# A change to a kernel

A Trainium2 kernel in Tile. Each change is traced through the code before it is run; then its result is given, and at the end why.

## The inputs

From the reference program:

~~~python
D_MODEL = 1024
BATCH = 1
SEQ = 256
DEPTH = 2
CHUNK = 64
EPS = 1e-6
LRU_WIDTH = D_MODEL
LRU_BLOCKS = 16
LRU_BLOCK_DIM = LRU_WIDTH // LRU_BLOCKS
LRU_CONV = 4
LRU_C = 8.0
RET_QK_DIM = 256
RET_V_DIM = 512
RET_HEADS = D_MODEL // RET_QK_DIM
RET_QK = RET_HEADS * RET_QK_DIM
RET_V = RET_HEADS * RET_V_DIM
ROPE_BASE = 10000.0
SC_WIDTH = D_MODEL
SC_CONV = 3
D_FF = 2816
SPLIT_SIZES = (LRU_WIDTH, LRU_WIDTH, RET_QK, RET_QK, RET_V, RET_V,
               SC_WIDTH, SC_WIDTH, SC_WIDTH, 3 * D_MODEL)
MIX_IN = sum(SPLIT_SIZES)
DEPTH_2 = 1
HEAD_DIM = 64
N_HEADS_A = 8
N_KV_A = 2
GROUP_A = N_HEADS_A // N_KV_A
WINDOW_A = 128
N_HEADS_B = 8
DILATED_PATTERNS = ((128, 1), (512, 4), (2048, 16))
WIDTH_A = N_HEADS_A * HEAD_DIM
WIDTH_B = N_HEADS_B * HEAD_DIM
D_MIX = WIDTH_A + WIDTH_B
KV_WIDTH_A = N_KV_A * HEAD_DIM
D_IN_PROJ = WIDTH_A + 2 * KV_WIDTH_A + 3 * WIDTH_B
N_BIAS_HEADS = N_HEADS_A + N_HEADS_B
NUM_BUCKETS = 32
MAX_DISTANCE = 1024
D_FF_2 = 4 * D_MODEL
def setup_inputs(seed=0):
    out = dict(first_inputs(seed))
    for name, value in second_inputs(seed + 1).items():
        if name != "x":
            out[name + "_2"] = value
    return out
def setup_inputs(seed=0):
    import zlib
    import numpy as np
    out = dict(_drawn_inputs(seed))
    spreads = {}
    factors = {'lru_b_a': 8.0,
     'lru_b_x': 8.0,
     'ffn2_pre_g': 3.499,
     'ffn2_post_g': 4.916,
     'g_pre_mix_2': 3.913,
     'sink_a_2': 8.0,
     'g_out_a_2': 33.301,
     'g_out_b_2': 34.359,
     'g_post_mix_2': 17.157,
     'g_pre_mlp_2': 20.73,
     'g_post_mlp_2': 26.655,
     'b_ple_gate_2': 38.738,
     'g_post_ple_2': 36.418}
    for name, (base, spread) in spreads.items():
        noise = np.random.default_rng([zlib.crc32(name.encode()), seed]).standard_normal(out[name].shape)
        drawn = base * np.exp(spread * noise) if base else spread * noise
        out[name] = __import__('jax').numpy.asarray(drawn.astype(out[name].dtype))
    for name, factor in factors.items():
        out[name] = (out[name] * factor).astype(out[name].dtype)
    return out
~~~

## The kernel

This version passes the check below.

~~~python
import math
from contextlib import ExitStack
import numpy as np
import concourse.bass as bass
import concourse.tile as tile
from concourse import mybir
from concourse._compat import with_exitstack
from concourse.masks import make_identity
F32 = mybir.dt.float32
F32R = mybir.dt.float32r
I32 = mybir.dt.int32
AF = mybir.ActivationFunctionType
ALU = mybir.AluOpType
AX = mybir.AxisListType
P = 128
D = 1024
S = 256
L = 2
DFF = 2816
EPS = 1e-6
NG = 334
NEG = -1e30
CONV = 2
WR = 6
WG = 8
WL0 = 6
WL1 = 7
WS0 = 8
WS1 = 12
NRAW = 3
NW = 5
NGN = 3
NB4 = 12
NB2 = 6
WH = 6
WU = 9
WM = 12
WT = 6
GAINS = (
    ["ffn1_pre_g", "ffn1_post_g", "mix_pre_g", "mix_post_g", "ffn2_pre_g", "ffn2_post_g"],
    ["g_pre_mix_2", "g_post_mix_2", "g_pre_mlp_2", "g_post_mlp_2", "g_post_ple_2", "b_ple_gate_2"],
)
GROW = {}
for _l in range(L):
    for _n in GAINS[0]:
        GROW[_n, _l] = len(GROW)
for _n in GAINS[1]:
    GROW[_n, 0] = len(GROW)
GROW["g_out_2", 0] = len(GROW)
@with_exitstack
def build(ctx: ExitStack, tc: tile.TileContext, a: dict, plan: list, stop=None):
    nc = tc.nc
    V, A, G, T = nc.vector, nc.scalar, nc.gpsimd, nc.tensor
    def pool(name, bufs, **kw):
        return ctx.enter_context(tc.tile_pool(name=name, bufs=bufs, **kw))
    const = pool("const", 1)
    rawp = pool("raw", NRAW)
    wp = pool("w", NW)
    gp = pool("g", NGN)
    b4p = pool("b4", NB4)
    b2p = pool("b2", NB2)
    sm = pool("sm", 6)
    psO = pool("pso", 2, space=bass.MemoryType.PSUM)
    psC = pool("psc", 2, space=bass.MemoryType.PSUM)
    psT = pool("pst", 2, space=bass.MemoryType.PSUM)
    dram = pool("dram", 1, space=bass.MemoryType.DRAM)
    ident = const.tile([P, P], F32, name="ident")
    make_identity(nc, ident)
    mhalf = const.tile([P, 1], F32, name="mhalf")
    G.memset(mhalf, -0.5)
    junk = const.tile([P, D], mybir.dt.bfloat16, name="junk")
    x = [const.tile([P, D], F32, name=f"x{t}") for t in range(2)]
    uh = [const.tile([P, 8, P], F32R, name=f"uh{t}") for t in range(2)]
    ul = [const.tile([P, 8, P], F32R, name=f"ul{t}") for t in range(2)]
    r2 = [None, None]
    count = [0]
    pend = []
    tail = [None]
    def b4(name, dt=F32):
        return b4p.tile([P, D], dt, tag="b4", name=name)
    def b2(name, dt=F32):
        return b2p.tile([P, 512], dt, tag="b2", name=name)
    def small(name, n=1):
        return sm.tile([P, n], F32, tag=f"sm{n}", name=name)
    def tpbank(name="tp"):
        return psT.tile([P, 512], F32, tag="tp", name=name)
    def convert(wh, wl, raw, sl):
        A.copy(wh[:, sl], raw[:, sl])
        V.tensor_tensor(wl[:, sl], raw[:, sl], wh[:, sl].bitcast(F32), ALU.subtract)
    def load(rec, parts):
        gi = len(plan)
        plan.append(rec)
        raw = rawp.tile([P, 2048], F32, tag="raw", name=f"raw{gi}")
        wh = wp.tile([P, 2048], F32R, tag="wh", name=f"wh{gi}")
        wl = wp.tile([P, 2048], F32R, tag="wl", name=f"wl{gi}")
        step = 2048 // parts
        for h in range(0, 2048, step):
            tail[0] = nc.sync.dma_start(raw[:, h:h + step], a["wts"][gi, :, h:h + step])
        return raw, wh, wl
    def fetch(dst, src):
        with tc.issue_after(tail[0].ins if hasattr(tail[0], "ins") else tail[0]):
            nc.sync.dma_start(dst, src)
    ready = {}
    def grp(*rec):
        n = rec[-1]
        if rec in ready:
            raw, wh, wl = ready.pop(rec)
        else:
            raw, wh, wl = load(rec, 1)
            step = 2048 // CONV
            for h in range(0, 2048, step):
                convert(wh, wl, raw, slice(h, h + step))
        return wh.rearrange("p (k n) -> p k n", n=n), wl.rearrange("p (k n) -> p k n", n=n)
    def mm3(ps, xh, xl, wh, wl, first, last):
        T.matmul(ps, xh, wh, start=first, stop=False)
        T.matmul(ps, xh, wl, start=False, stop=False)
        T.matmul(ps, xl, wh, start=False, stop=last)
        count[0] += 1
        while pend and pend[0][0] <= count[0]:
            pend.pop(0)[1]()
    def later(n, fn):
        due = count[0] + n
        i = len(pend)
        while i and pend[i - 1][0] > due:
            i -= 1
        pend.insert(i, (due, fn))
    def flush():
        while pend:
            pend.pop(0)[1]()
    def gain(name, l=0):
        g = gp.tile([P, D], F32, tag="gain", name=f"gain_{name}_{l}")
        fetch(g, a["gains"][GROW[name, l]].partition_broadcast(P))
        return g
    def rstd(src, mul, n):
        ss = small("ss")
        A.activation(junk[:, :n], src, AF.Square, accum_out=ss)
        return inv_rms(ss, mul, n)
    def inv_rms(ss, mul, n):
        ms = small("ms")
        G.tensor_scalar(ms, ss, mul / n, mul * EPS, ALU.mult, ALU.add)
        r = small("r")
        G.tensor_tensor(r, ms, mhalf, ALU.pow)
        return r
    def split(hi, lo, src):
        A.copy(hi, src)
        V.tensor_tensor(lo, src, hi.bitcast(F32), ALU.subtract)
    def transp(src, n, cb, wait=0):
        def bank(b):
            m = min(4, n - b)
            tp = tpbank().rearrange("p (j n) -> p j n", n=P)
            for j in range(m):
                T.transpose(tp[:, j, :], src[:, (b + j) * P:(b + j + 1) * P], ident)
            cb(b, m, tp[:, :m, :])
        for b in range(0, n, 4):
            if wait:
                later(wait + b // 4, lambda b=b: bank(b))
            else:
                bank(b)
    def tr_split(hi, lo, src, n, wait=0):
        transp(src, n, lambda b, m, tp: split(hi[:, b:b + m, :], lo[:, b:b + m, :], tp), wait)
    def pre_boundary(gpost, gpre):
        xg = []
        for t in range(2):
            g = b4(f"xg{t}")
            V.tensor_tensor(g, x[t], gpre, ALU.mult)
            xg.append(g)
        V.tensor_tensor(gpre, gpre, gpost, ALU.mult)
        return xg, gpre
    def boundary(t, o, gpost, mul, pre, wait=0):
        if pre is not None:
            xg, gg = pre
            u = b4(f"u{t}")
            V.tensor_tensor(u, o, gg, ALU.mult)
        t1 = b4(f"t1_{t}")
        V.tensor_tensor(t1, o, gpost, ALU.mult)
        r = rstd(o, mul, D)
        if pre is not None:
            V.scalar_tensor_tensor(u, u, r, xg[t], ALU.mult, ALU.add)
            tr_split(uh[t], ul[t], u, 8, wait)
        V.scalar_tensor_tensor(x[t], t1, r, x[t], ALU.mult, ALU.add)
        if pre is not None:
            r2[t] = rstd(x[t], 1.0, D)
    def win(name, l, c0, n=512):
        kn = 2048 // n
        return [grp(name, l, k, kn, c0, n) for k in range(0, 8, kn)]
    def wout(name, l, k0, nk):
        return [grp(name, l, k, 2, 0, D) for k in range(k0, k0 + nk, 2)]
    def proj(gs, t, n=512, n0=0, nn=None):
        nn = n if nn is None else nn
        ps = psC.tile([P, 512], F32, tag="c", name="c")[:, :nn]
        kn = 2048 // n
        for k in range(8):
            wh, wl = gs[k // kn]
            sl = slice(n0, n0 + nn)
            mm3(ps, uh[t][:, k, :], ul[t][:, k, :], wh[:, k % kn, sl], wl[:, k % kn, sl], k == 0, k == 7)
        return ps
    def new_o():
        return [psO.tile([P, D], F32, tag="o", name=f"o{t}") for t in range(2)]
    def acc_out(o, gs, xh, xl, first, last):
        for gi, (wh, wl) in enumerate(gs):
            for j in range(2):
                k = 2 * gi + j
                for n in range(2):
                    sl = slice(n * 512, n * 512 + 512)
                    mm3(o[:, sl], xh[:, k, :], xl[:, k, :], wh[:, j, sl], wl[:, j, sl],
                        first and k == 0, last and k == 2 * len(gs) - 1)
    def hl(name):
        hh = b4(name + "h", F32R).rearrange("p (t k n) -> p t k n", t=2, n=P)
        ll = b4(name + "l", F32R).rearrange("p (t k n) -> p t k n", t=2, n=P)
        return hh, ll
    def ffn(l, w, gpost, gpre):
        o = new_o()
        hs = {}
        widths = [512] * 5 + [256]
        def gate(c, t, gs, sil):
            n = widths[c]
            ps = proj(gs, t, n)
            sil[t] = b2("sil")[:, :n]
            A.activation(sil[t], ps, AF.Silu, scale=r2[t])
        def up(c, t, gs, sil):
            n = widths[c]
            ps = proj(gs, t, n)
            V.scalar_tensor_tensor(sil[t], ps, r2[t], sil[t], ALU.mult, ALU.mult)
            tr_split(hs[c][0][:, t], hs[c][1][:, t], sil[t], n // P, WH)
        def out(c, gs, t):
            acc_out(o[t], gs, hs[c][0][:, t], hs[c][1][:, t], c == 0, c == 5)
        def wo(c):
            return wout(w + "_w_out", l, c * 4, widths[c] // P)
        for c in range(6):
            n = widths[c]
            hs[c] = hl(f"h{c}")
            sil = [None, None]
            g_gs = win(w + "_w_in", l, c * 512, n)
            if c == 0:
                gate(c, 0, g_gs, sil)
                u_gs = win(w + "_w_in", l, DFF + c * 512, n)
                up(c, 0, u_gs, sil)
                gate(c, 1, g_gs, sil)
                up(c, 1, u_gs, sil)
            else:
                for t in range(2):
                    gate(c, t, g_gs, sil)
                u_gs = win(w + "_w_in", l, DFF + c * 512, n)
                for t in range(2):
                    up(c, t, u_gs, sil)
            if c >= 2:
                gs = wo(c - 2)
                for t in range(2):
                    out(c - 2, gs, t)
        g4, g5 = wo(4), wo(5)
        gpo = gain(*gpost)
        pre = pre_boundary(gpo, gain(*gpre))
        for t in range(2):
            out(4, g4, t)
            out(5, g5, t)
            boundary(t, o[t], gpo, 4.0, pre, WU)
    cst = const.tile([P, L, 12, 8], F32, name="cst")
    CW, CB, BA, BX, LAM, SW = 0, 4, 5, 6, 7, 8
    cos = const.tile([P, 2, P], F32, name="cos")
    sin = const.tile([P, 2, P], F32, name="sin")
    nsp = const.tile([P, L, 8], F32, name="nsp")
    psp = const.tile([P, L, 8], F32, name="psp")
    def prep():
        fetch(cst, a["cst"])
        posi = const.tile([P, 2], I32, name="posi")
        fetch(posi, a["positions"])
        posf = const.tile([P, 2], F32, name="posf")
        V.tensor_copy(posf, posi)
        ang = b2("ang")[:, :256].rearrange("p (t f) -> p t f", f=P)
        invf = b2("invf")[:, :P]
        fetch(invf, a["invf"].partition_broadcast(P))
        for t in range(2):
            V.tensor_scalar(ang[:, t, :], invf, posf[:, t:t + 1], None, ALU.mult)
        kk = b2("kk").rearrange("p (a t f) -> p a t f", a=2, f=P)
        kh, kl = kk[:, 0], kk[:, 1]
        magic = 12582912.0
        V.tensor_scalar(kl, ang, 1.0 / (2 * math.pi), magic, ALU.mult, ALU.add)
        V.tensor_scalar(kl, kl, magic, None, ALU.subtract)
        V.tensor_scalar(kh, kl, 1.0 / 2048.0, magic, ALU.mult, ALU.add)
        V.tensor_scalar(kh, kh, magic, 2048.0, ALU.subtract, ALU.mult)
        V.tensor_tensor(kl, kl, kh, ALU.subtract)
        rest = 2 * math.pi
        for i in range(4):
            e = math.floor(math.log2(rest))
            q = 2.0 ** (e - 11)
            c = math.floor(rest / q) * q
            rest -= c
            for k in (kh, kl):
                V.scalar_tensor_tensor(ang, k, -c, ang, ALU.mult, ALU.add)
        lim = 3.1415925
        V.tensor_scalar(ang, ang, lim, -lim, ALU.min, ALU.max)
        A.activation(sin, ang, AF.Sin)
        A.activation(ang, ang, AF.Abs)
        hpi = const.tile([P, 1], F32, name="hpi")
        G.memset(hpi, math.pi / 2)
        A.activation(cos, ang, AF.Sin, bias=hpi, scale=-1.0)
        lam = cst[:, :, LAM, :]
        e = const.tile([P, L, 8], F32, name="lse")
        z = const.tile([P, L, 8], F32, name="lsz")
        z2 = const.tile([P, L, 8], F32, name="lsz2")
        A.activation(e, lam, AF.Abs)
        A.activation(e, e, AF.Exp, scale=-1.0)
        V.tensor_scalar(z, e, 2.0, None, ALU.add)
        V.reciprocal(z, z)
        V.tensor_tensor(z, z, e, ALU.mult)
        V.tensor_tensor(z2, z, z, ALU.mult)
        V.memset(e, 1.0 / 17.0)
        for n in (15, 13, 11, 9, 7, 5, 3, 1):
            V.tensor_tensor(e, e, z2, ALU.mult)
            V.tensor_scalar(e, e, 1.0 / n, None, ALU.add)
        V.tensor_tensor(e, e, z, ALU.mult)
        V.tensor_scalar(z, lam, -1.0, 0.0, ALU.mult, ALU.max)
        V.scalar_tensor_tensor(e, e, 2.0, z, ALU.mult, ALU.add)
        V.tensor_scalar(psp, e, 8.0, None, ALU.mult)
        V.tensor_scalar(nsp, e, -8.0, None, ALU.mult)
    def mixer(l, gpost, gpre):
        W = "w_mix_in"
        def chunk_tok(c0, n, cb):
            gs = [win(W, l, c0 + 512 * c) for c in range(n)]
            for t in range(2):
                for c in range(n):
                    cb(c, t, proj(gs[c], t))
        def chunks(c0, n, cb):
            for c in range(n):
                gs = win(W, l, c0 + 512 * c)
                for t in range(2):
                    cb(c, t, proj(gs, t))
        def ch(tile_):
            return tile_.rearrange("p (k s) -> p k s", s=S)
        def to_ch(dst, tmp, t):
            def cb(b, m, tp):
                A.copy(dst[:, b:b + m, t * P:(t + 1) * P], tp)
            transp(tmp, 4, cb, WT)
        xa = [None, None]
        def xa_cb(c, t, ps):
            if xa[c] is None:
                xa[c] = ch(b4(f"xa{c}"))
            tmp = b2("xat")
            A.activation(tmp, ps, AF.Copy, scale=r2[t])
            to_ch(xa[c], tmp, t)
        wab = gp.tile([P, 2, 8, 64], F32, tag="gain", name="wab")
        fetch(wab, a["wab"][l])
        chunk_tok(0, 2, xa_cb)
        def col(row, k):
            return cst[:, l, row, k:k + 1]
        lru = []
        ya = [None, None]
        def lru_half(c):
            xt = xa[c]
            xc = ch(b4(f"xc{c}"))
            for j in range(4):
                k = 4 * c + j
                A.activation(xc[:, j, :], xt[:, j, :], AF.Identity, bias=col(CB, k), scale=col(CW + 3, k))
                for s in range(1, 4):
                    V.scalar_tensor_tensor(xc[:, j, s:], xt[:, j, :S - s], col(CW + 3 - s, k), xc[:, j, s:],
                                           ALU.mult, ALU.add)
            rr, ii = ch(b4(f"rr{c}")), ch(b4(f"ii{c}"))
            for g, (dst, brow) in enumerate(((rr, BA), (ii, BX))):
                for j0 in range(0, 4, 2):
                    ps = tpbank().rearrange("p (j s) -> p j s", s=S)
                    for j in range(2):
                        for b in (0, 64):
                            T.matmul(ps[b:b + 64, j, :], wab[b:b + 64, g, 4 * c + j0 + j, :], xc[b:b + 64, j0 + j, :],
                                     start=True, stop=True)
                    for j in range(2):
                        A.activation(dst[:, j0 + j, :], ps[:, j, :], AF.Sigmoid, bias=col(brow, 4 * c + j0 + j))
            V.tensor_tensor(ii, ii, xc, ALU.mult)
            aa, tt = ch(b4(f"aa{c}")), ch(b4(f"tt{c}"))
            for j in range(4):
                k = 4 * c + j
                A.activation(aa[:, j, :], rr[:, j, :], AF.Exp, scale=nsp[:, l, k:k + 1])
                A.activation(tt[:, j, :], rr[:, j, :], AF.Tanh, scale=psp[:, l, k:k + 1])
            V.tensor_tensor(rr, aa, aa, ALU.mult)
            V.scalar_tensor_tensor(tt, rr, 1.0, tt, ALU.add, ALU.mult)
            A.activation(tt, tt, AF.Sqrt)
            V.tensor_tensor(tt, tt, ii, ALU.mult)
            V.memset(aa[:, :, 0:1], 0.0)
            V.tensor_tensor_scan(rr.rearrange("p k s -> p (k s)"), aa.rearrange("p k s -> p (k s)"),
                                 tt.rearrange("p k s -> p (k s)"), 0.0, ALU.mult, ALU.add)
            V.tensor_tensor(rr, rr, ya[c], ALU.mult)
            h, lo = ch(b4(f"lh{c}", F32R)), ch(b4(f"ll{c}", F32R))
            split(h, lo, rr)
            lru.append((h, lo))
        def ya_cb(c, t, ps):
            if ya[c] is None:
                ya[c] = ch(b4(f"ya{c}"))
            tmp = b2("yat")
            A.activation(tmp, ps, AF.Gelu_apprx_tanh, scale=r2[t])
            to_ch(ya[c], tmp, t)
        chunks(1024, 2, ya_cb)
        later(WL0, lambda: lru_half(0))
        later(WL1, lambda: lru_half(1))
        pt = [None, None]
        for c in range(2):
            scs = [None, None]
            gs = win(W, l, 9216 + 512 * c)
            for t in range(2):
                scs[t] = b2("scs")
                A.activation(scs[t], proj(gs, t), AF.Copy, scale=r2[t])
            pt[c] = ch(b4(f"pt{c}"))
            gs = win(W, l, 10240 + 512 * c)
            for t in range(2):
                V.scalar_tensor_tensor(scs[t], proj(gs, t), r2[t], scs[t], ALU.mult, ALU.mult)
                to_ch(pt[c], scs[t], t)
        sco = []
        for c in range(2):
            z = ch(b4(f"z{c}"))
            for j in range(4):
                k = 4 * c + j
                A.activation(z[:, j, :], pt[c][:, j, :], AF.Copy, scale=col(SW + 2, k))
                for s in range(1, 3):
                    V.scalar_tensor_tensor(z[:, j, s:], pt[c][:, j, :S - s], col(SW + 2 - s, k), z[:, j, s:],
                                           ALU.mult, ALU.add)
            gs = win(W, l, 8192 + 512 * c)
            h, lo = ch(b4(f"sh{c}", F32R)), ch(b4(f"sl{c}", F32R))
            for t in range(2):
                tmp = b2("sbt")
                A.activation(tmp, proj(gs, t), AF.Copy, scale=r2[t])
                def cb(b, m, tp, z=z, h=h, lo=lo, sl=slice(t * P, (t + 1) * P)):
                    V.tensor_tensor(z[:, :, sl], tp, z[:, :, sl], ALU.mult)
                    split(h[:, :, sl], lo[:, :, sl], z[:, :, sl])
                transp(tmp, 4, cb, WT)
            sco.append((h, lo))
        acc = [None, None]
        def branch(name, parts):
            o = new_o()
            for c in range(2):
                gs = wout(name, l, 4 * c, 4)
                for t in range(2):
                    sl = slice(t * P, (t + 1) * P)
                    acc_out(o[t], gs, parts[c][0][:, :, sl], parts[c][1][:, :, sl], c == 0, c == 1)
            return o
        def gate_first(o):
            def cb(c, t, ps):
                if acc[t] is None:
                    acc[t] = b4(f"acc{t}")
                sg = b2("sg")
                A.activation(sg, ps, AF.Sigmoid, scale=r2[t])
                sl = slice(512 * c, 512 * c + 512)
                V.tensor_tensor(acc[t][:, sl], o[t][:, sl], sg, ALU.mult)
            return cb
        def gate_add(o):
            def cb(c, t, ps):
                sg = b2("sg")
                A.activation(sg, ps, AF.Sigmoid, scale=r2[t])
                sl = slice(512 * c, 512 * c + 512)
                V.tensor_tensor(sg, o[t][:, sl], sg, ALU.mult)
                V.tensor_tensor(acc[t][:, sl], acc[t][:, sl], sg, ALU.add)
            return cb
        o = branch("w_lru_out", lru)
        chunks(11264, 2, gate_first(o))
        o = branch("w_sc_out", sco)
        chunks(13312, 2, gate_add(o))
        qT, kT = [None, None], [None, None]
        def rope_cb(dst):
            def cb(c, t, ps):
                if dst[c] is None:
                    dst[c] = ch(b4("qkh", F32R)), ch(b4("qkl", F32R))
                pv = ps.rearrange("p (e f) -> p e f", f=P)
                av, bv = b2("ra"), b2("rb")
                cb_ = cos[:, t:t + 1, :].to_broadcast([P, 4, P])
                sb_ = sin[:, t:t + 1, :].to_broadcast([P, 4, P])
                V.scalar_tensor_tensor(av.rearrange("p (e f) -> p e f", f=P), pv, r2[t], cb_, ALU.mult, ALU.mult)
                V.scalar_tensor_tensor(bv.rearrange("p (e f) -> p e f", f=P), pv, r2[t], sb_, ALU.mult, ALU.mult)
                a4 = av.rearrange("p (h e f) -> p h e f", e=2, f=P)
                b4_ = bv.rearrange("p (h e f) -> p h e f", e=2, f=P)
                V.tensor_tensor(a4[:, :, 0, :], a4[:, :, 0, :], b4_[:, :, 1, :], ALU.subtract)
                V.tensor_tensor(a4[:, :, 1, :], a4[:, :, 1, :], b4_[:, :, 0, :], ALU.add)
                sl = slice(t * P, (t + 1) * P)
                transp(av, 4, lambda b, m, tp: split(dst[c][0][:, :, sl], dst[c][1][:, :, sl], tp), WT)
            return cb
        dec = []
        for h2 in range(2):
            d = gp.tile([P, 2, 384], F32, tag="gain", name=f"dec{h2}")
            fetch(d, a["dec"][:, 2 * h2:2 * h2 + 2, :])
            dec.append(d)
        chunks(2048, 2, rope_cb(qT))
        chunks(3072, 2, rope_cb(kT))
        sc = []
        def scores(h2):
            st = b4(f"s{h2}")[:, :768].rearrange("p (h n) -> p h n", n=384)
            for hh in range(2):
                ps = tpbank("sp")
                for jt, (c0, i0) in enumerate(((0, 0), (256, P))):
                    for e in range(2):
                        for p_, (i, j) in enumerate(((0, 0), (0, 1), (1, 0))):
                            T.matmul(ps[:, c0:c0 + S - i0], kT[h2][i][:, 2 * hh + e, jt * P:(jt + 1) * P],
                                     qT[h2][j][:, 2 * hh + e, i0:], start=e + p_ == 0, stop=e == 1 and p_ == 2)
                V.tensor_tensor(st[:, hh, :], ps[:, :384], dec[h2][:, hh, :], ALU.mult)
            sc.append(st)
        later(WS0, lambda: scores(0))
        later(WS1, lambda: scores(1))
        vv = {}
        def v_cb(c, t, ps):
            if c % 2 == 0:
                vv[t, c // 2] = [b4("v", F32R).rearrange("p (h n) -> p h n", n=512) for _ in range(2)]
            vh, vl = [v[:, c % 2, :] for v in vv[t, c // 2]]
            A.activation(vh, ps, AF.Copy, scale=r2[t])
            V.scalar_tensor_tensor(vl, ps, r2[t], vh.bitcast(F32), ALU.mult, ALU.subtract)
        def v_pair(h2):
            chunks(4096 + 1024 * h2, 2, lambda c, t, ps: v_cb(c + 2 * h2, t, ps))
        rets = []
        def ret_head(h):
            rh, rl = hl(f"ret{h}")
            gs = win(W, l, 6144 + 512 * h)
            st = [b2("st", F32R)[:, :384] for _ in range(2)]
            split(st[0], st[1], sc[h // 2][:, h % 2, :])
            for t in range(2):
                sg = b2("sg")
                A.activation(sg, proj(gs, t), AF.Silu, scale=r2[t])
                ps = tpbank("av")
                prods = [(st[i][:, (j + t) * P:(j + t + 1) * P], vv[j, h // 2][k][:, h % 2, :])
                         for j in range(t + 1) for i, k in ((0, 0), (0, 1), (1, 0))]
                for n, (lhs, rhs) in enumerate(prods):
                    T.matmul(ps, lhs, rhs, start=n == 0, stop=n == len(prods) - 1)
                r = rstd(ps, 1.0, 512)
                V.scalar_tensor_tensor(sg, ps, r, sg, ALU.mult, ALU.mult)
                tr_split(rh[:, t], rl[:, t], sg, 4, WR)
            rets.append((rh, rl))
        o = new_o()
        def ret_out(h):
            gs = wout("w_ret_out", l, 4 * h, 4)
            for t in range(2):
                acc_out(o[t], gs, rets[h][0][:, t], rets[h][1][:, t], h == 0, h == 3)
        v_pair(0)
        ret_head(0)
        ret_head(1)
        ret_out(0)
        v_pair(1)
        ret_head(2)
        ret_out(1)
        ret_head(3)
        ret_out(2)
        ret_out(3)
        mix = [None, None]
        cbg = gate_add(o)
        def gb_cb(c, t, ps):
            if mix[t] is None:
                mix[t] = (b4(f"mh{t}", F32R).rearrange("p (k n) -> p k n", n=P),
                          b4(f"ml{t}", F32R).rearrange("p (k n) -> p k n", n=P))
            cbg(c, t, ps)
            tr_split(mix[t][0][:, 4 * c:4 * c + 4, :], mix[t][1][:, 4 * c:4 * c + 4, :],
                     acc[t][:, 512 * c:512 * c + 512], 4, WG)
        chunk_tok(12288, 2, gb_cb)
        gs = wout("w_mix_out", l, 0, 8)
        gpo = gain(*gpost)
        pre = pre_boundary(gpo, gain(*gpre))
        o = new_o()
        for t in range(2):
            acc_out(o[t], gs, mix[t][0], mix[t][1], True, True)
            boundary(t, o[t], gpo, 1.0, pre, WM)
    class Done(Exception):
        pass
    def mark(name):
        if stop == name:
            raise Done
    def bias_prep():
        tab = const.tile([33, 16], F32, name="tab")
        fetch(tab[:32, :], a["rel_bias_table_2"])
        V.memset(tab[32:33, :], 1.0)
        row = dram.tile([16, 512], F32, name="row")
        for i in range(2):
            oh = b2("oh")[:33, :]
            fetch(oh, a["onehot"][i])
            ps = tpbank("bps")[:8, :]
            T.matmul(ps, tab[:, 8 * i:8 * i + 8], oh, start=True, stop=True)
            rs = b2("rs")[:8, :]
            V.tensor_copy(rs, ps)
            fetch(row[8 * i:8 * i + 8, :], rs)
        return row
    def block2(row):
        W = "w_in_2"
        row_t, row_o = row.tensor, row.offset
        def tb(h0):
            t_ = gp.tile([P, 2, 384], F32, tag="gain", name="tb")
            fetch(t_, bass.AP(row_t, row_o + h0 * 512 + 1, [[1, P], [2048, 2], [1, 384]]))
            return t_
        sink = const.tile([P, 8], F32, name="sink")
        fetch(sink, a["sink_a_2"][0].partition_broadcast(P))
        def chT(name):
            return b4(name).rearrange("p (k s) -> p k s", s=S)
        def qk_cb(dst, t, ps):
            tmp = b2("qkt")
            A.activation(tmp, ps, AF.Copy, scale=r2[t])
            transp(tmp, 4, lambda b, m, tp: A.copy(dst[:, :, t * P:(t + 1) * P], tp), WT)
        kva = b4("kva").rearrange("p (a t n) -> p a t n", a=4, t=2)
        ka = kva[:, 0].rearrange("p t n -> p (t n)")
        va = kva[:, 1]
        def kva_cb(t, ps):
            tmp = b2("kvt")
            A.activation(tmp[:, :P], ps[:, :P], AF.Copy, scale=r2[t])
            A.activation(va[:, t, :], ps[:, P:2 * P], AF.Copy, scale=r2[t])
            transp(tmp, 1, lambda b, m, tp: A.copy(ka[:, t * P:(t + 1) * P], tp[:, 0, :]), WT)
        sk = sink.rearrange("p (e i) -> p i e", e=2)
        class Attn:
            def __init__(self, is_b):
                self.is_b = is_b
                self.den = sm.tile([P, 4, 2, 2], F32, tag="den", name="den", bufs=2)
                self.mx = sm.tile([P, 4, 2, 2], F32, tag="mx", name="mx", bufs=2)
                self.raw = b4("pvs")
                self.s = {}
            def probs(self, i, q, kk):
                tbl = tb((8 if self.is_b else 0) + i)
                ps = psO.tile([P, D], F32, tag="o", name="sp").rearrange("p (e t j) -> p e t j", e=2, t=2)
                for t in range(2):
                    for e in range(2):
                        T.matmul(ps[:, e, t, :], q[64 * e:64 * e + 64, i, t * P:(t + 1) * P],
                                 kk[64 * e:64 * e + 64, :], start=True, stop=True)
                s = self.s[i] = b4("s").rearrange("p (e t j) -> p e t j", e=2, t=2)
                for e in range(2):
                    tv = bass.AP(tbl.tensor, tbl.offset + 384 * e + 255, [tbl.ap[0], [P, 2], [-1, S]])
                    V.scalar_tensor_tensor(s[:, e], ps[:, e], 0.125, tv, ALU.mult, ALU.add)
                m = self.mx[:, i]
                V.tensor_reduce(m, s, axis=AX.X, op=ALU.max)
                if not self.is_b:
                    V.tensor_tensor(m, m, sk[:, i, :].unsqueeze(2).to_broadcast([P, 2, 2]), ALU.max)
                nm = small("nm", 4).rearrange("p (e t) -> p e t", e=2)
                V.tensor_scalar(nm, m, -1.0, None, ALU.mult)
                for t in range(2):
                    for e in range(2):
                        A.activation(s[:, e, t, :], s[:, e, t, :], AF.Exp, bias=nm[:, e, t:t + 1],
                                     accum_out=self.den[:, i, e, t:t + 1])
            def values(self, i, vt):
                s = self.s.pop(i)
                pts = []
                for t in range(2):
                    tp = tpbank().rearrange("p (e j n) -> p e j n", e=2, j=2)
                    for e in range(2):
                        for j in range(2):
                            T.transpose(tp[:, e, j, :], s[:, e, t, j * P:(j + 1) * P], ident)
                    pt = b2("pt").rearrange("p (e j n) -> p e j n", e=2, j=2)
                    if t == 0:
                        V.tensor_copy(pt, tp)
                    else:
                        A.copy(pt, tp)
                    pts.append(pt)
                pv = tpbank("pv")[:, :256].rearrange("p (t e d) -> p t e d", t=2, e=2)
                for t in range(2):
                    for e in range(2):
                        for j in range(2):
                            T.matmul(pv[:, t, e, :], pts[t][:, e, j, :], vt(j, 4 * e + i), start=j == 0, stop=j == 1)
                A.copy(self.raw.rearrange("p (t e i d) -> p t e i d", t=2, e=2, i=4)[:, :, :, i, :], pv)
            def finish(self):
                den = self.den
                if not self.is_b:
                    es = small("es", 16).rearrange("p (i e t) -> p i e t", e=2, t=2)
                    V.tensor_tensor(es, sk.unsqueeze(3).to_broadcast([P, 4, 2, 2]), self.mx, ALU.subtract)
                    A.activation(es, es, AF.Exp)
                    V.tensor_tensor(den, den, es, ALU.add)
                V.reciprocal(den, den)
                hi, lo = hl("ao")
                raw = self.raw.rearrange("p (t n) -> p t n", t=2)
                for t in range(2):
                    out = raw[:, t]
                    ov = out.rearrange("p (e i d) -> p e i d", e=2, d=64)
                    rd = den[:, :, :, t].rearrange("p i e -> p e i").unsqueeze(3).to_broadcast([P, 2, 4, 64])
                    V.tensor_tensor(ov, ov, rd, ALU.mult)
                    r = rstd(out, 1.0, 512)
                    g0 = 512 if self.is_b else 0
                    V.scalar_tensor_tensor(out, out, r, goa[:, g0:g0 + 512], ALU.mult, ALU.mult)
                    tr_split(hi[:, t], lo[:, t], out, 4)
                return hi, lo
        qa, qb, kb = chT("qa"), chT("qb"), chT("kb")
        vb = b4("vb").rearrange("p (t n) -> p t n", t=2)
        gq = win(W, 0, 0)
        gk = win(W, 0, 512, 256)
        for t in range(2):
            qk_cb(qa, t, proj(gq, t))
            kva_cb(t, proj(gk, t, 256))
        flush()
        goa = gain("g_out_2")
        at_a = Attn(False)
        va_of = lambda j, h: va[:, j, 64 * (h // 4):64 * (h // 4) + 64]
        vb_of = lambda j, h: vb[:, j, 64 * h:64 * h + 64]
        at_a.probs(0, qa, ka)
        at_a.probs(1, qa, ka)
        at_a.values(0, va_of)
        at_a.probs(2, qa, ka)
        at_a.values(1, va_of)
        at_a.probs(3, qa, ka)
        at_a.values(2, va_of)
        at_a.values(3, va_of)
        oa_ = at_a.finish()
        gq = win(W, 0, 768)
        for t in range(2):
            qk_cb(qb, t, proj(gq, t))
        gk = win(W, 0, 1280)
        for t in range(2):
            qk_cb(kb, t, proj(gk, t))
        flush()
        at_b = Attn(True)
        at_b.probs(0, qb, kb[:, 0, :])
        at_b.probs(1, qb, kb[:, 1, :])
        gv = win(W, 0, 1792)
        for t in range(2):
            A.activation(vb[:, t, :], proj(gv, t), AF.Copy, scale=r2[t])
        at_b.values(0, vb_of)
        at_b.probs(2, qb, kb[:, 2, :])
        at_b.values(1, vb_of)
        at_b.probs(3, qb, kb[:, 3, :])
        at_b.values(2, vb_of)
        at_b.values(3, vb_of)
        ob_ = at_b.finish()
        praw = b4("praw")[:, :512].rearrange("p (k s) -> p k s", s=S)
        fetch(praw, a["pT"])
        ph, pl = b2("ph", F32R).rearrange("p (k s) -> p k s", s=S), b2("pl", F32R).rearrange("p (k s) -> p k s", s=S)
        split(ph, pl, praw)
        o = new_o()
        gsa = wout("w_o_2", 0, 0, 4)
        acc_out(o[0], gsa, oa_[0][:, 0], oa_[1][:, 0], True, False)
        ple = [b4(f"ple{t}") for t in range(2)]
        wh, wl = grp("w_ple_proj_2", 0, 0, 2, 0, D)
        for t in range(2):
            for c in range(2):
                ps = psC.tile([P, 512], F32, tag="c", name="c")
                sl, st = slice(512 * c, 512 * c + 512), slice(t * P, (t + 1) * P)
                for k in range(2):
                    mm3(ps, ph[:, k, st], pl[:, k, st], wh[:, k, sl], wl[:, k, sl], k == 0, k == 1)
                A.copy(ple[t][:, sl], ps)
        gsb = wout("w_o_2", 0, 4, 4)
        gpo = gain("g_post_mix_2")
        pre = pre_boundary(gpo, gain("g_pre_mlp_2"))
        for t in range(2):
            if t == 1:
                acc_out(o[1], gsa, oa_[0][:, 1], oa_[1][:, 1], True, False)
            acc_out(o[t], gsb, ob_[0][:, t], ob_[1][:, t], False, True)
            boundary(t, o[t], gpo, 1.0, pre, WM)
        mark("attn")
        o = new_o()
        hs = {}
        def up(c, t, gs):
            ps = proj(gs, t)
            h = b2("mh")
            A.activation(h, ps, AF.Relu, scale=r2[t])
            V.tensor_tensor(h, h, h, ALU.mult)
            tr_split(hs[c][0][:, t], hs[c][1][:, t], h, 4, WH)
        def down(c, gs, t):
            acc_out(o[t], gs, hs[c][0][:, t], hs[c][1][:, t], c == 0, c == 7)
        for c in range(8):
            if c != 1:
                hs[c] = hl(f"h{c}")
            if c == 0:
                g0 = win("w_up_2", 0, 0)
                hs[1] = hl("h1")
                g1 = win("w_up_2", 0, 512)
                for t in range(2):
                    up(0, t, g0)
                    up(1, t, g1)
            elif c > 1:
                gs = win("w_up_2", 0, 512 * c)
                for t in range(2):
                    up(c, t, gs)
                gs = wout("w_down_2", 0, 4 * (c - 2), 4)
                for t in range(2):
                    down(c - 2, gs, t)
        g6, g7 = wout("w_down_2", 0, 24, 4), wout("w_down_2", 0, 28, 4)
        gpo = gain("g_post_mlp_2")
        for t in range(2):
            down(6, g6, t)
            down(7, g7, t)
            boundary(t, o[t], gpo, 1.0, None)
            tr_split(uh[t], ul[t], x[t], 8, WU)
        gs = [win("w_ple_gate_2", 0, 512 * c) for c in range(2)]
        bg = gain("b_ple_gate_2")
        gpo = gain("g_post_ple_2")
        for t in range(2):
            z, pg = b4(f"z{t}"), b4(f"pg{t}")
            V.tensor_tensor(pg, ple[t], gpo, ALU.mult)
            parts = [(0, 0, 512), (1, 0, 512)] if t == 0 else [(0, 0, 512), (1, 0, 256), (1, 256, 256)]
            ss = small("ssp", len(parts))
            for i, (c, n0, n) in enumerate(parts):
                sl = slice(512 * c + n0, 512 * c + n0 + n)
                V.tensor_tensor(z[:, sl], proj(gs[c], t, 512, n0, n), bg[:, sl], ALU.add)
                A.activation(z[:, sl], z[:, sl], AF.Sigmoid)
                V.tensor_tensor(ple[t][:, sl], z[:, sl], ple[t][:, sl], ALU.mult)
                A.activation(junk[:, :n], ple[t][:, sl], AF.Square, accum_out=ss[:, i:i + 1])
                V.tensor_tensor(pg[:, sl], z[:, sl], pg[:, sl], ALU.mult)
            tot = small("tot")
            V.tensor_reduce(tot, ss, axis=AX.X, op=ALU.add)
            r = inv_rms(tot, 1.0, D)
            for h in range(0, D, 512):
                sl = slice(h, h + 512)
                V.scalar_tensor_tensor(x[t][:, sl], pg[:, sl], r, x[t][:, sl], ALU.mult, ALU.add)
                nc.sync.dma_start(a["out"][t * P:(t + 1) * P, sl], x[t][:, sl])
    try:
        g0 = const.tile([P, 8], F32, name="g0")
        def first_u(t, between):
            for b in range(0, 8, 4):
                tp = tpbank().rearrange("p (j n) -> p j n", n=P)
                for j in range(4):
                    k = b + j
                    T.transpose(tp[:, j, :], x[t][:, k * P:(k + 1) * P], ident)
                for j in range(4):
                    k = b + j
                    A.activation(uh[t][:, k, :], tp[:, j, :], AF.Copy, scale=g0[:, k:k + 1])
                    V.scalar_tensor_tensor(ul[t][:, k, :], tp[:, j, :], g0[:, k:k + 1], uh[t][:, k, :].bitcast(F32),
                                           ALU.mult, ALU.subtract)
                    between(k)
        with tc.manual_schedule(engines={mybir.EngineType.Activation, mybir.EngineType.DVE}):
            A.copy(junk[:, :P], ident)
            nc.sync.dma_start(x[0], a["x"][:P, :])
            nc.sync.dma_start(g0, a["g0"])
            recs = [("ffn1_w_in", 0, k, 4, c, 512) for c in (0, DFF) for k in (0, 4)]
            for i in range(2):
                ready[recs[i]] = load(recs[i], 4 - 2 * i)
            nc.sync.dma_start(x[1], a["x"][P:, :])
            for i in range(2, 4):
                ready[recs[i]] = load(recs[i], 1)
            raw, wh, wl = ready[recs[0]]
            def between(k):
                if k in (0, 2, 4, 6):
                    convert(wh, wl, raw, slice(256 * k, 256 * k + 512))
            first_u(0, between)
            r2[0] = rstd(x[0], 1.0, D)
            for i in range(1, 4):
                raw, wh, wl = ready[recs[i]]
                for h in range(0, 2048, 1024):
                    convert(wh, wl, raw, slice(h, h + 1024))
                if i == 2:
                    first_u(1, lambda k: None)
                    r2[1] = rstd(x[1], 1.0, D)
        for l in range(L):
            ffn(l, "ffn1", ("ffn1_post_g", l), ("mix_pre_g", l))
            mark(f"x{l}a")
            if l == 0:
                prep()
                row = bias_prep()
            mixer(l, ("mix_post_g", l), ("ffn2_pre_g", l))
            mark(f"x{l}b")
            ffn(l, "ffn2", ("ffn2_post_g", l), ("ffn1_pre_g", 1) if l == 0 else ("g_pre_mix_2", 0))
            mark(f"x{l}c")
        block2(row)
    except Done:
        for t in range(2):
            nc.sync.dma_start(a["out"][t * P:(t + 1) * P, :], x[t])
def _bucket(rel):
    half, exact = 16, 8
    n = np.abs(rel)
    nf = np.maximum(n, 1).astype(np.float32)
    large = exact + (np.log(nf / np.float32(exact)) / np.float32(math.log(1024 / exact))
                     * np.float32(half - exact)).astype(np.int32)
    return np.where(rel > 0, half, 0) + np.where(n < exact, n, np.minimum(large, half - 1))
def _constants():
    c = {}
    c["invf"] = np.power(10000.0, (-np.arange(P, dtype=np.float32) / np.float32(P)).astype(np.float64)).astype(np.float32)
    i = np.arange(S)
    ci, cj = i[None, :] // 64, i[:, None] // 64
    dist = np.abs(i[None, :] - i[:, None]).astype(np.float64)
    dec = np.zeros((P, 4, 384), np.float32)
    for h in range(4):
        m = np.where(cj <= ci, np.exp(np.log1p(-2.0 ** (-5.0 - h)) * dist), 0.0) / 16.0
        dec[:, h, :S] = m[:P]
        dec[:, h, S:] = m[P:, P:]
    c["dec"] = dec
    rel = np.arange(512) - 255
    cnt = (np.abs(rel) <= 64) * 1 + (rel % 4 == 0) * 1 + (rel % 16 == 0) * 1
    oh = np.zeros((2, 33, 512), np.float32)
    b = _bucket(rel)
    for k, ok in enumerate((np.abs(rel) <= 128, cnt > 0)):
        oh[k, b[ok], np.nonzero(ok)[0]] = 1.0
        oh[k, 32, ~ok] = NEG
    oh[1, 32, cnt > 0] = np.log(cnt[cnt > 0].astype(np.float64)).astype(np.float32)
    c["onehot"] = oh[:, :, ::-1]
    return c
def _layout(inputs):
    d = {}
    d["x"] = inputs["x"][0]
    d["positions"] = inputs["positions"].astype(np.int32).reshape(2, P).T
    rows = np.zeros((len(GROW), D), np.float32)
    for (n, l), r in GROW.items():
        if n == "g_out_2":
            rows[r] = np.concatenate([inputs["g_out_a_2"][0], inputs["g_out_b_2"][0]])
        else:
            rows[r] = inputs[n][l]
    d["gains"] = rows
    d["g0"] = inputs["ffn1_pre_g"][0].reshape(8, P).T
    def cols(v):
        return v.reshape(L, -1, 8, P).transpose(3, 0, 1, 2)
    d["cst"] = np.concatenate([cols(inputs[n]) for n in (
        "lru_conv_w", "lru_conv_b", "lru_b_a", "lru_b_x", "lru_lambda", "sc_conv_w")]
        + [np.zeros((P, L, 1, 8), np.float32)], axis=2)
    w = np.stack([inputs["lru_w_a"], inputs["lru_w_x"]], axis=1).reshape(L, 2, 8, P, 64)
    d["wab"] = w.transpose(0, 3, 1, 2, 4)
    d["rel_bias_table_2"] = inputs["rel_bias_table_2"]
    d["sink_a_2"] = inputs["sink_a_2"]
    d["pT"] = inputs["p_2"][0, 0].T.reshape(2, P, S).transpose(1, 0, 2)
    d.update(_constants())
    return {k: np.ascontiguousarray(v) for k, v in d.items()}
def _weights(inputs, plan):
    w2 = inputs["w_in_2"]
    perm = np.arange(w2.shape[2])
    halves = np.arange(512).reshape(2, 4, 64).transpose(1, 0, 2).reshape(-1)
    for c in (0, 768, 1280):
        perm[c:c + 512] = c + halves
    src = dict(inputs)
    src["w_in_2"] = w2[:, :, perm]
    w = np.empty((NG, P, 2048), np.float32)
    for i, (name, l, k0, kn, c0, n) in enumerate(plan):
        blk = src[name][l][k0 * P:(k0 + kn) * P, c0:c0 + n]
        w[i] = blk.reshape(kn, P, n).transpose(1, 0, 2).reshape(P, 2048)
    return w
def _program(inputs, stop=None):
    import concourse.bacc as _bacc
    nc = _bacc.Bacc("TRN2", target_bir_lowering=False, num_devices=1)
    arrays = _layout(inputs)
    args = {n: nc.dram_tensor(n, v.shape, mybir.dt.from_np(v.dtype), kind="ExternalInput").ap()
            for n, v in arrays.items()}
    args["wts"] = nc.dram_tensor("wts", (NG, P, 2048), F32, kind="ExternalInput").ap()
    args["out"] = nc.dram_tensor("out", (S, D), F32, kind="ExternalOutput").ap()
    plan = []
    with tile.TileContext(nc) as tc:
        build(tc, args, plan, stop)
    arrays["wts"] = _weights(inputs, plan)
    return nc, arrays, plan
def kernel(**inputs):
    from concourse.bass_utils import run_bass_kernel_spmd as _run
    inputs = {k: np.asarray(v) for k, v in inputs.items()}
    nc, arrays, _ = _program(inputs)
    r = _run(nc, [arrays], core_ids=[0])
    return r.results[0]["out"].reshape(1, S, D)
~~~

## The check

Each version is built for the chip and then run in the instruction-level simulator with its race detector on. The run must end, and the outputs must be finite and agree with the reference within bounds. A version can fail by a data race, a semaphore race, a deadlock, NaN or inf, wrong values, a read of memory that it has not written, or a refusal by the build. The simulator fills memory that was never written with NaN and refuses most reads of bytes that still belong to an earlier tile. Tile gives a tile its slot at its first write; tiles of one tag take their slots in the order in which the code first writes them, while other ready work may be reordered; a deadlock over slots is found when the kernel is built.

## Change 1, to the kernel above

~~~diff
--- before.py
+++ after.py
@@ -21,6 +21,14 @@
 NG = 334
 NEG = -1e30
 CONV = 2
+F_XA = 0
+WSTEP = 2
+WY = 3
+F_YA = 1
+F_P = 0
+F_SB = 0
+F_R = 1
+F_QK = 0
 WR = 6
 WG = 8
 WL0 = 6
@@ -32,7 +40,7 @@
 NGN = 3
 NB4 = 12
 NB2 = 6
-WH = 6
+WH = 12
 WU = 9
 WM = 12
 WT = 6
@@ -156,6 +164,18 @@
                 later(wait + b // 4, lambda b=b: bank(b))
             else:
                 bank(b)
+    def flip(dst, src, n, wait, done=None):
+        sv = src[:, :n * P].rearrange("p (k n) -> p k n", n=P)
+        def strip(q):
+            for j in range(4):
+                V.transpose(dst[32 * j:32 * j + 32, :, 32 * q:32 * q + 32], sv[32 * q:32 * q + 32, :, 32 * j:32 * j + 32])
+            if q == 3 and done:
+                done()
+        for q in range(4):
+            later(wait + q * WSTEP, lambda q=q: strip(q))
+    def dve_split(hi, lo, src, n, wait):
+        t_ = b2("ht")[:, :n * P].rearrange("p (k n) -> p k n", n=P)
+        flip(t_, src, n, wait, lambda: split(hi, lo, t_))
     def tr_split(hi, lo, src, n, wait=0):
         transp(src, n, lambda b, m, tp: split(hi[:, b:b + m, :], lo[:, b:b + m, :], tp), wait)
     def pre_boundary(gpost, gpre):
@@ -221,7 +241,7 @@
             n = widths[c]
             ps = proj(gs, t, n)
             V.scalar_tensor_tensor(sil[t], ps, r2[t], sil[t], ALU.mult, ALU.mult)
-            tr_split(hs[c][0][:, t], hs[c][1][:, t], sil[t], n // P, WH)
+            dve_split(hs[c][0][:, t, :n // P], hs[c][1][:, t, :n // P], sil[t], n // P, WH)
         def out(c, gs, t):
             acc_out(o[t], gs, hs[c][0][:, t], hs[c][1][:, t], c == 0, c == 5)
         def wo(c):
@@ -327,7 +347,9 @@
                     cb(c, t, proj(gs, t))
         def ch(tile_):
             return tile_.rearrange("p (k s) -> p k s", s=S)
-        def to_ch(dst, tmp, t):
+        def to_ch(dst, tmp, t, dve=False):
+            if dve:
+                return flip(dst[:, :, t * P:(t + 1) * P], tmp, 4, WY)
             def cb(b, m, tp):
                 A.copy(dst[:, b:b + m, t * P:(t + 1) * P], tp)
             transp(tmp, 4, cb, WT)
@@ -337,7 +359,7 @@
                 xa[c] = ch(b4(f"xa{c}"))
             tmp = b2("xat")
             A.activation(tmp, ps, AF.Copy, scale=r2[t])
-            to_ch(xa[c], tmp, t)
+            to_ch(xa[c], tmp, t, F_XA)
         wab = gp.tile([P, 2, 8, 64], F32, tag="gain", name="wab")
         fetch(wab, a["wab"][l])
         chunk_tok(0, 2, xa_cb)
@@ -386,7 +408,7 @@
                 ya[c] = ch(b4(f"ya{c}"))
             tmp = b2("yat")
             A.activation(tmp, ps, AF.Gelu_apprx_tanh, scale=r2[t])
-            to_ch(ya[c], tmp, t)
+            to_ch(ya[c], tmp, t, F_YA)
         chunks(1024, 2, ya_cb)
         later(WL0, lambda: lru_half(0))
         later(WL1, lambda: lru_half(1))
@@ -401,7 +423,7 @@
             gs = win(W, l, 10240 + 512 * c)
             for t in range(2):
                 V.scalar_tensor_tensor(scs[t], proj(gs, t), r2[t], scs[t], ALU.mult, ALU.mult)
-                to_ch(pt[c], scs[t], t)
+                to_ch(pt[c], scs[t], t, F_P)
         sco = []
         for c in range(2):
             z = ch(b4(f"z{c}"))
@@ -419,7 +441,11 @@
                 def cb(b, m, tp, z=z, h=h, lo=lo, sl=slice(t * P, (t + 1) * P)):
                     V.tensor_tensor(z[:, :, sl], tp, z[:, :, sl], ALU.mult)
                     split(h[:, :, sl], lo[:, :, sl], z[:, :, sl])
-                transp(tmp, 4, cb, WT)
+                if F_SB:
+                    t_ = b2("ht").rearrange("p (k n) -> p k n", n=P)
+                    flip(t_, tmp, 4, WT, lambda cb=cb, t_=t_: cb(0, 4, t_))
+                else:
+                    transp(tmp, 4, cb, WT)
             sco.append((h, lo))
         acc = [None, None]
         def branch(name, parts):
@@ -467,7 +493,10 @@
                 V.tensor_tensor(a4[:, :, 0, :], a4[:, :, 0, :], b4_[:, :, 1, :], ALU.subtract)
                 V.tensor_tensor(a4[:, :, 1, :], a4[:, :, 1, :], b4_[:, :, 0, :], ALU.add)
                 sl = slice(t * P, (t + 1) * P)
-                transp(av, 4, lambda b, m, tp: split(dst[c][0][:, :, sl], dst[c][1][:, :, sl], tp), WT)
+                if F_QK:
+                    dve_split(dst[c][0][:, :, sl], dst[c][1][:, :, sl], av, 4, WT)
+                else:
+                    transp(av, 4, lambda b, m, tp: split(dst[c][0][:, :, sl], dst[c][1][:, :, sl], tp), WT)
             return cb
         dec = []
         for h2 in range(2):
@@ -515,7 +544,7 @@
                     T.matmul(ps, lhs, rhs, start=n == 0, stop=n == len(prods) - 1)
                 r = rstd(ps, 1.0, 512)
                 V.scalar_tensor_tensor(sg, ps, r, sg, ALU.mult, ALU.mult)
-                tr_split(rh[:, t], rl[:, t], sg, 4, WR)
+                (dve_split(rh[:, t], rl[:, t], sg, 4, WR) if F_R else tr_split(rh[:, t], rl[:, t], sg, 4, WR))
             rets.append((rh, rl))
         o = new_o()
         def ret_out(h):
@@ -733,7 +762,7 @@
             h = b2("mh")
             A.activation(h, ps, AF.Relu, scale=r2[t])
             V.tensor_tensor(h, h, h, ALU.mult)
-            tr_split(hs[c][0][:, t], hs[c][1][:, t], h, 4, WH)
+            dve_split(hs[c][0][:, t], hs[c][1][:, t], h, 4, WH)
         def down(c, gs, t):
             acc_out(o[t], gs, hs[c][0][:, t], hs[c][1][:, t], c == 0, c == 7)
         for c in range(8):
~~~

### Trace

1. Hunks in order.
- New constants: F_XA, F_P, F_SB, F_QK = 0; F_YA, F_R = 1; WSTEP = 2, WY = 3. WH goes from 6 to 12.
- New `flip`: four deferred `strip` closures, each with four Vector 32x32 block transposes, SBUF to SBUF.
- New `dve_split`: one extra "b2" tile ("ht"), then `split` from SBUF rather than from a PSUM "tp" bank.
- ffn `up`: `dve_split` in place of `tr_split`, outputs sliced to `:n // P`.
- `to_ch` gains `dve`; xa passes 0, ya passes 1, pt passes 0.
- sbt and rope gain branches that are off.
- `ret_head`: `dve_split` with WR = 6.
- block2 `up`: `dve_split` with WH = 12.

2. Is the block mapping a full transpose? `V.transpose(dst[32 * j:32 * j + 32, :, 32 * q:32 * q + 32], sv[32 * q:32 * q + 32, :, 32 * j:32 * j + 32])`. The Trainium skill says the Vector transpose works on independent 32x32 blocks. For column block k, source (32q+r, k, 32j+c) goes to (32j+c, k, 32q+r). Placing block (q, j) at (j, q) makes a full 128x128 transpose, so over q and j every partition and column is covered. One input, one output, both SBUF, shapes [32, n, 32]. With a single tensor input the instruction cannot have two SBUF inputs in different quadrants. Each strip q alone fills only columns 32q to 32q+31 of every 128-column group.

3. Shapes in `dve_split`. For n = 512, `t_` is [P, 4, 128] and `hs[c][0][:, t, :4]` is [P, 4, 128]. For the last ffn chunk, n = 256: `t_` is [P, 2, 128] and the slice `:2` agrees. The operands match.

4. Does `out` read hs before the strips finish? Each proj is 8 `mm3` calls, so with WH = 12 strips fall due at +12, +14, +16, +18. Trip c = 0: up(0,0) ends at count 16, strips at 28 to 34; up(0,1) ends at 32, strips at 44 to 50. out(0) starts only in c = 2, at 96. Last trip: up(5,0) ends at C, up(5,1) at C+8, out(3) runs to C+24, out(4,0) to C+32. The last strips are due at C+18 and C+26, before out(5,0). That order holds.

5. Do six "b2" slots suffice, now that "ht" is added? A slot is taken at first write.
- ffn c = 0: at 28, sil00, sil01 and ht00 (3). At 48: sil01, ht01, sil10, sil11 (4). Middle trip c = 2: at 80, sil11, ht11, sil20, sil21 (4).
- ret_head, strips at +6 to +12 from the end M of the t = 0 product: at M+8, two st, sg0, ht0, sg1 (5). Entering the next head, sg0, ht0, sg1 and two new st (5), and two of them free after 4 more mm3.
- block2 mlp: h at 8, 16, 24, 32; at 24: h0, ht0, h1, h2 (4).
- yat: two at most.
No point exceeds six, so a slot cycle does not appear from these counts.

6. Are the rets complete before `ret_out`? ret_head(0) ends at M with strips to M+12; ret_head(1) adds 16 calls before ret_out(0). For the last head, ret_out(2) supplies 16 before ret_out(3). Enough.

7. Now ya. `to_ch(ya[c], tmp, t, F_YA)` returns `flip(dst[:, :, t * P:(t + 1) * P], tmp, 4, WY)`, with strips at +3, +5, +7, +9. The old path used `transp(tmp, 4, cb, WT)`: a single bank at +6. Readers: `later(WL0, lambda: lru_half(0))` and `later(WL1, lambda: lru_half(1))`, with WL0 = 6, WL1 = 7 unchanged. Does each reader come after the last strip?

Let N be the count when the final `ya_cb(1, 1, ...)` runs. Nothing calls `mm3` between that callback and the two `later` lines, so these also take N as base.
- ya[0], t = 0: based at N-24, last strip N-15. t = 1: N-16, last strip N-7.
- ya[1], t = 0: N-8, last strip at N+1.
- ya[1], t = 1: strips at N+3, N+5, N+7, N+9.
- lru_half(0) at N+6, lru_half(1) at N+7.

8. Tie order at N+7: `later` inserts after entries with equal due (`pend[i - 1][0] > due`), so strip 2 precedes lru_half(1). Strip 3 has due N+9 and stays behind. At count N+7 the `mm3` loop pops strip 2, then lru_half(1); strip 3 is emitted two products later. `lru_half` itself calls `T.matmul` directly, never `mm3`, so the count does not move inside it.

9. What is read: `V.tensor_tensor(rr, rr, ya[c], ALU.mult)` with c = 1 reads all of ya[1], [P, 4, 256]. Strip 3 of t = 1 writes columns 128+96 to 128+127, that is 224 to 255 of each of the four k groups, on all 128 partitions. These bytes have no earlier writer under this tile: t = 0 writes 0 to 127, strips 0 to 2 write 128 to 223. Tile tracks dependencies in emission order, so the read is not made to wait for strip 3; strip 3 becomes a write after the read. Could anything else write them? `ya[c] = ch(b4(...))` only allocates, no memset. The gap stands.

10. What the bytes hold: ya[1] sits in one of 12 "b4" slots that the first ffn (xg, u, t1, h) and the mixer's xa have used. Columns 224 to 255 either still belong to a former tile or were never written. Either way the read is of bytes that this tile has not written.

11. lru_half(0) at N+6 reads ya[0], complete at N-7, so only the second half fails. The disabled flags leave xa, pt, sbt and rope on the old path.

12. Weighing: layout, slot counts and the other consumers hold. The certain fault, in layer 0's mixer and fixed by trace-time counts on every schedule, is lru_half(1) reading ya[1] columns 224 to 255 before strip 3 writes them. The forecast is a refusal for an unwritten or stale read; NaN or wrong values would only be its downstream form.

Verdict before the run: it reads memory that it has not written, or goes out of bounds (chance of passing: 3 in 100).

### Result

The version read memory that it had not written, or went out of bounds.

~~~text
RuntimeError: Attempt to read data for sbuf tensor ya1_2052 (id: 230) accessed memory that's potentially conflicting with
  - xg0_1518 (line 88, id: 164)
~~~

## Trying a fix

Steps 7 to 12 found it. In the message, `ya1_2052` is `ya[1]`, and `xg0_1518` is the earlier `b4` tile, made at line 88, whose bytes remain where strip 3 has yet to write. `WL1` must place `lru_half(1)` behind the strip due at N+9.

~~~diff
--- before.py
+++ after.py
@@ -33,5 +33,5 @@
 WG = 8
 WL0 = 6
-WL1 = 7
+WL1 = 10
 WS0 = 8
 WS1 = 12
~~~

With `WL1 = 10`, `lru_half(1)` is emitted at N+10, after the last strip at N+9, so all of `ya[1]` has a writer that its read waits for. `lru_half(0)` may stay at N+6, since `ya[0]` is complete at N-7. Between N+7 and N+10 only `scs[0]` takes a slot, in `b2`; `pt[0]` is first written at N+30, so `b4` keeps its order. A later fault in the retention or second block's strips remains possible. Chance of passing: 88 in 100.

The patched version passed the check.

The run confirms that `lru_half(1)` at N+10 follows strip 3 and that the flipped stores build and give right values; it was not run on a chip. The patch cures the fault, keeps all of the change, and gives up only three `mm3` calls of earlier emission. The forecast's "only `scs[0]` takes a slot" is false beyond `b2` and `b4`: the second `proj` also first writes its `psC` tile there.

## Why change 1 failed

The deciding rule is in the code: `later` fixes emission order by count, and a read emitted before its writer has no dependence on it. In the kernel before the change, one bank at N+6 filled the last half of `ya[1]` in a single step, ahead of the reader at N+7.

A chip would also multiply old bytes into the LRU output (not run), since the read precedes the write in program order.

The trace in hindsight. Steps 7 to 9 decided it, and they hold. The recount gives the same strip counts, a "b2" figure of at most five of the six slots, and the same 16-call gaps before `ret_out`. The first run settles step 10's open choice: the bytes still belonged to a former tile. The patched version keeps `WSTEP = 2`, `WY = 3`, `dve_split` and `WH = 12`, so its pass bears out what steps 2 to 6 conclude about layout, slots and the other readers.

To carry over. When one deferred write is split into several parts spread over a trace-time counter, compare the due count of the last part with the count at which every reader is emitted, deferred or not, ties included.
